# A change to a kernel

A Trainium2 kernel in Tile. Each change is traced through the code before it is run; then its result is given, and at the end why.

## The inputs

From the reference program:

~~~python
D_MODEL = 1024
BATCH = 1
SEQ = 1024
DEPTH = 1
D_MIX = D_MODEL
D_MLSTM = D_MIX // 2
N_MLSTM_HEADS = 4
MLSTM_HEAD_DIM = D_MLSTM // N_MLSTM_HEADS
D_NA = D_MIX - D_MLSTM
N_NA_HEADS = 8
NA_HEAD_DIM = D_NA // N_NA_HEADS
GRID_W = 64
WIN_H_MAX = 8
WIN_W = 16
CHUNK = 128
CONV_W = 3
N_GATE = 4 * N_MLSTM_HEADS
D_FF = 4 * D_MODEL
D_PLE = 256
RMS_EPS = 1e-6
SPLITS = (D_MLSTM, D_MLSTM, D_MLSTM, D_MLSTM, N_GATE, D_NA, D_NA, D_NA)
D_IN_PROJ = sum(SPLITS)
kernel_name = "hybrid_mlstm_natten_block"
_first_inputs = setup_inputs
_narrow_inputs = setup_inputs
~~~

The reference program's inputs, by name, type and shape:

~~~text
x: float32 [1, 1024, 1024]
p: float32 [1, 1, 1024, 256]
norm1_g: float32 [1, 1024]
w_in: float32 [1, 1024, 3600]
conv_w: float32 [1, 3, 1024]
conv_b: float32 [1, 1024]
gate_b: float32 [1, 16]
mlstm_norm_g: float32 [1, 4, 128]
q_norm_g: float32 [1, 8, 64]
k_norm_g: float32 [1, 8, 64]
rpb: float32 [1, 8, 15, 31]
w_out: float32 [1, 1024, 1024]
norm2_g: float32 [1, 1024]
w_ff1: float32 [1, 1024, 4096]
w_ff2: float32 [1, 4096, 1024]
ple_norm_g: float32 [1, 1024]
w_ple_gate: float32 [1, 1024, 1024]
w_ple_up: float32 [1, 256, 1024]
~~~

## The kernel

This version passes the check below. Parts that the changes do not touch are left out, as marked.

~~~python
from contextlib import ExitStack, contextmanager
import numpy as np
import concourse.bacc as _bacc
import concourse.bass as bass
import concourse.tile as tile
from concourse import mybir
from concourse._compat import with_exitstack
from concourse.bass_utils import run_bass_kernel_spmd
F32 = mybir.dt.float32
F32R = mybir.dt.float32r
AF = mybir.ActivationFunctionType
ALU = mybir.AluOpType
PSUM = bass.MemoryType.PSUM
DRAM = bass.MemoryType.DRAM
P = 128
T = 1024
D = 1024
KT = 8
NB0 = 3
LAG = 3
FINI = 2
NV1 = 2
PREP0 = (1, 3, 5)
PREPU = (1, 3, 5)
FILLU = ((1, 1, 1, 1, 1, 1, 0, 0), (0, 1, 0, 1, 0, 1, 0, 1), (1, 0, 1, 0, 1, 0, 1, 0), (1,) * 8)
TBC = (1, 2, 3, 4)
ORD = ('n0', 'm1', 'n1', 'm2', 'n2', 'm3', 'n3', 'm0')
GMC = (0, 2, 3, 4, 5)
FF = 4096
NEG = -1.0e30
EPS = 1e-6
KC0 = (0, 8, 24, 40)
KW = (24, 32, 32, 24)
V_G1, V_G2, V_G3, V_CW, V_CB, V_QG, V_KG, V_NG = 0, 8, 16, 24, 48, 56, 60, 64
NVEC = 68
C_ID, C_TF, C_TB, C_MF, C_MB, C_BLK, C_CM = 0, 128, 256, 384, 512, 640, 768
NCON = 768 + KW[0] + KW[1]
@with_exitstack
def tile_block(ctx, tc, xT, pT, w_in, w_out, w_ff1, w_ff2, w_gate, w_up, vecs, gate_b, rpbp, con,
               outT, dbg=None):
    nc = tc.nc
    dbg = dbg or {}
    V, S, G, TE = nc.vector, nc.scalar, nc.gpsimd, nc.tensor
    def dump(name, ap):
        if name in dbg:
            nc.sync.dma_start(dbg[name], ap)
    cp = ctx.enter_context(tc.tile_pool(name="cp", bufs=1))
    big = ctx.enter_context(tc.tile_pool(name="big", bufs=1))
    wp_ctx = tc.tile_pool(name="wp", bufs=2)
    wp = wp_ctx.__enter__()
    dr = ctx.enter_context(tc.tile_pool(name="dr", bufs=1, space=DRAM))
    pmm = ctx.enter_context(tc.tile_pool(name="pmm", bufs=3, space=PSUM))
    def utile(name):
        return big.tile([P, T], F32R, tag="u", bufs=16, name=name)
    def utile32(name):
        return big.tile([P, T], F32, tag="u", bufs=16, name=name)
    def htile(name, dt=F32):
        return big.tile([P, T], dt, tag="h", bufs=8, name=name)
    def mmps(name):
        return pmm.tile([P, 512], F32, tag="mm", name=name)
    vec = cp.tile([P, NVEC], F32, name="vec")
    x_raw = {}
    def vcol(off, j):
        return vec[:, off + j : off + j + 1]
    cn = cp.tile([P, NCON], F32, name="cn")
    ident = cn[:, C_ID : C_ID + P]
    blk = cn[:, C_BLK : C_BLK + P]
    ones = cp.tile([P, P], F32, name="ones")
    V.memset(ones, 1.0)
    warm = cp.tile([P, 1], F32, name="warm")
    S.activation(warm, ones[:, 0:1], AF.Copy)
    mhalf = cp.tile([P, 64], F32, name="mhalf")
    V.memset(mhalf, -0.5)
    qgs = cp.tile([P, 4], F32, name="qgs")
    Rb = cp.tile([P, T], F32, name="Rb")
    vd = dr.tile([T, 512], F32, name="vd")
    ogd = dr.tile([T, 512], F32, name="ogd")
    nvd = dr.tile([4, 64, 4, 4, P], F32, name="nvd")
    qnd = [dr.tile([P, T], F32, name=f"qnd{t}") for t in range(8)]
    upd = [dr.tile([P, T], F32, name=f"upd{e}") for e in range(8)]
    mqd = [dr.tile([P, T], F32, name=f"mqd{t}") for t in range(8)]
    zd = [dr.tile([P, FF // 256, T], F32, name=f"zd{i}") for i in range(3)]
    zd.append(dr.tile([P, FF // 256, 512], F32, name="zd3"))
    Md = dr.tile([P, P], F32, name="Md")
    rnd = [dr.tile([16, P], F32, name=f"rnd{t}") for t in range(8)]
    tabI = [dr.tile([P, 30 * KW[cb]], F32, name=f"tabI{cb}") for cb in range(2)]
    tabU = [dr.tile([P, 30 * KW[cb]], F32, name=f"tabU{cb}") for cb in range(2)]
    mark = {}
    @contextmanager
    def after(*names):
        with ExitStack() as st:
            for n in names:
                st.enter_context(tc.issue_after(mark[n]))
            yield
    def split(pool, raw, n, tag, name, bufs=None, act_hi=True, lo_eng=None, hl=None):
        hi, lo = hl or [pool.tile([P, n], F32R, tag=tag + x_, name=name + x_, bufs=bufs) for x_ in "hl"]
        if act_hi:
            mark["hi"] = S.activation(hi, raw, AF.Copy).ins
        else:
            V.tensor_copy(hi, raw)
        mark["lo"] = (lo_eng or V).tensor_tensor(lo, raw, hi.bitcast(F32), op=ALU.subtract).ins
        return hi, lo
    def load_w(src, kt, n, name, pool=None, tag="w", act_hi=True, inplace=False):
        pool = pool or wp
        raw = lo = pool.tile([P, kt * n], F32R if inplace else F32, tag=tag + "r", name=name + "r", bufs=3)
        if inplace:
            raw = lo.bitcast(F32)
        mark["ld"] = nc.sync.dma_start(raw.rearrange("p (k n) -> p k n", n=n), src).ins
        hl = (pool.tile([P, kt * n], F32R, tag=tag + "h", name=name + "h"), lo) if inplace else None
        hi, lo = split(pool, raw, kt * n, tag, name, act_hi=act_hi, hl=hl)
        v = lambda t: t.rearrange("p (k n) -> p k n", n=n)
        return v(hi), v(lo)
    def wview(w, k0, k1, c0, c1):
        return w[k0 * P : k1 * P, c0:c1].rearrange("(k p) n -> p k n", p=P)
    def passes(ahi, alo, bhi, blo):
        return ((ahi, bhi), (ahi, blo), (alo, bhi))
    def sumsq_to_rstd(acc, cols, name):
        n = len(cols)
        ps = mmps(name + "ps")
        for i in range(n):
            TE.matmul(ps[:, i : i + 1], acc[:, i * P : (i + 1) * P], ones[:, 0:1], start=True, stop=True)
        ms = cp.tile([P, KT], F32, tag="ms", name=name + "ms", bufs=2)
        mark["ms"] = V.tensor_scalar(ms[:, :n], ps[:, :n], 1.0 / D, EPS, op0=ALU.mult, op1=ALU.add).ins
        rs = cp.tile([P, KT], F32, tag="rs", name=name + "rs", bufs=2)
        mark["rs"] = G.tensor_tensor(rs[:, :n], ms[:, :n], mhalf[:, :n], op=ALU.pow).ins
        return rs
    def bcast_rstd(rs, cols, name, ps_=None):
        for i0 in range(0, len(cols), 4):
            pr = (ps_ or mmps)(f"{name}R{i0}")
            for i in range(i0, i0 + 4):
                TE.transpose(pr[:, (i - i0) * P : (i - i0 + 1) * P], rs[:, i : i + 1].broadcast_to([P, P]), ident)
            S.activation(Rb[:, cols[i0] * P : (cols[i0] + 4) * P], pr, AF.Copy)
    def sw_blocks(j, h1, h2, g1, g2, ta, tb, alloc, B, own, E_=None):
        def block(nm, src, g, E_=V):
            hi, lo = alloc(nm, j)
            if g is None:
                S.activation(hi, src, AF.Copy)
                E_.tensor_tensor(lo, src, hi.bitcast(F32), op=ALU.subtract)
            else:
                S.activation(hi, src, AF.Copy, scale=g)
                V.scalar_tensor_tensor(lo, src, g, hi.bitcast(F32), op0=ALU.mult, op1=ALU.subtract)
            B[nm, j] = hi, lo
        b11, b12, b21, b22 = h1[:, 0:512], h1[:, 512:], h2[:, 0:512], h2[:, 512:]
        d1, t3, t2, t4 = ta[:, 0:512], ta[:, 512:], tb[:, 0:512], tb[:, 512:]
# ... lines 145 to 147 left out
        S.activation(t3, b12, AF.Copy, scale=g1)
        V.scalar_tensor_tensor(t3, b22, g2, t3, op0=ALU.mult, op1=ALU.subtract)
        V.scalar_tensor_tensor(t2, b11, g1, t3, op0=ALU.mult, op1=ALU.add)
# ... lines 151 to 153 left out
        G.tensor_tensor(d1, b12, b11, op=ALU.subtract)
        block("t3", t3, None)
        block("t1", d1, g1)
        V.scalar_tensor_tensor(t4, b21, g2, t2, op0=ALU.mult, op1=ALU.subtract)
        block("t4", t4, None, E_ or V)
    def sw_prep(nm, srcs, s1, E_, mid=None):
        raw = []
        for f in range(2):
            r = wp.tile([P, T], F32, tag="wr", name=f"{nm}_{f}r", bufs=3)
            mark["ld"] = nc.sync.dma_start(r.rearrange("p (k n) -> p k n", n=P), srcs[f]).ins
            raw.append(r)
        a11, a12, a21, a22 = raw[0][:, 0:512], raw[0][:, 512:], raw[1][:, 0:512], raw[1][:, 512:]
        w = {}
        def put(t_, n, names, x_):
            hi, lo = split(wp, t_, n, "w", f"{nm}_{x_}")
            v = lambda y_: y_.rearrange("p (s k n) -> p s k n", k=4, n=P)
            for i, y_ in enumerate(names):
                w[y_] = v(hi)[:, i], v(lo)[:, i]
        put(raw[0], T, ("11", "12"), "a")
        E_.tensor_tensor(s1, a21, a22, op=ALU.add)
        E_.tensor_tensor(a21, a11, a21, op=ALU.subtract)
        E_.tensor_tensor(a11, s1, a11, op=ALU.subtract)
        E_.tensor_tensor(a12, a12, a11, op=ALU.subtract)
# ... lines 177 to 182 left out
        return w
    def sw_prods(nm, w, B, z, part, ps_):
        pss = {}
        def prod(an, bn, js=range(4)):
            ps = pss.get(an)
            if ps is None:
                ps = pss[an] = ps_(f"{nm}_{an}_{bn}")
            elif js[-1] == 3:
                js = (3,)
            for j in js:
                for i, (x_, y_) in enumerate(passes(w[an][0][:, j], w[an][1][:, j], *B[bn, j])):
                    TE.matmul(ps, x_, y_, start=j == 0 and i == 0, stop=j == 3 and i == 2)
            return ps
        def add(o, a, b):
            mark["add"] = V.tensor_tensor(o, a, b, op=ALU.add).ins
        c11, c12, c21, u2 = z[0][:, 0:512], z[0][:, 512:], z[1][:, 0:512], z[1][:, 512:]
# ... lines 199 to 213 left out
    def ps_mix(pool, tag):
        def ps_(name):
            nps[0] += 1
            return mmps(name) if nps[0] % 8 in (5, 6, 7) else pool.tile([P, 512], F32, tag=tag, name=name)
        return ps_
    uhi, ulo = [], []
    gates = cp.tile([P, KT, 16], F32, name="gates")
    gk = {n: cp.tile([P, 64], F32, name=n) for n in ("aa", "MP", "wpv", "wj", "enm")}
    pj_ctx = tc.tile_pool(name="pj", bufs=2)
    pj = pj_ctx.__enter__()
    gbb = pj.tile([P, 16], F32, name="gbb", bufs=1)
    m0p_ctx = tc.tile_pool(name="m0p", bufs=5, space=PSUM)
    m0p = m0p_ctx.__enter__()
    psq = ps_mix(m0p, "m0")
    def tok_proj(c0, nm, evac, steps=None, inplace=False):
        ws = []
        for k in (0, 4):
            ws.append(load_w(wview(w_in, k, k + 4, c0, c0 + 256), 4, 256, f"{nm}_{k}", inplace=inplace))
        return (steps or tok_steps)(ws, nm, evac)
    def tok_steps(ws, nm, evac):
        for j in range(KT):
            js = slice(j * P, (j + 1) * P)
            ps = mmps(f"{nm}p{j}")
            for k in range(KT):
                wh, wl = ws[k // 4]
                for i, (a, b) in enumerate(passes(uhi[k][:, js], ulo[k][:, js], wh[:, k % 4], wl[:, k % 4])):
                    mm = TE.matmul(ps[:, :256], a, b, start=k == 0 and i == 0, stop=k == KT - 1 and i == 2)
            mark["tk"] = mm.ins
            t_ = pj.tile([P, 256], F32, tag="B", name=f"{nm}t{j}", bufs=3)
            evac(t_, ps[:, :256], j)
            yield
    def tok_halves(ws, nm, evac):
        pss = [(mmps(f"{nm}p{j}") if j > 4 else m0p.tile([P, 512], F32, tag="m0", name=f"{nm}p{j}"))[:, :256] for j in range(KT)]
        for k in range(KT):
            wh, wl = ws[k // 4]
            for j in range(KT):
                js = slice(j * P, (j + 1) * P)
                ps = pss[j]
                for i, (a, b) in enumerate(passes(uhi[k][:, js], ulo[k][:, js], wh[:, k % 4], wl[:, k % 4])):
                    TE.matmul(ps, a, b, start=k == 0 and i == 0, stop=k == KT - 1 and i == 2)
                if k == KT - 1:
                    evac(pj.tile([P, 256], F32, tag="B", name=f"{nm}t{j}", bufs=3), ps, j)
            yield
    def proj_o(q, steps=None):
        cs = slice(q * 256, (q + 1) * 256)
        def evac(t_, ps, j):
            S.activation(t_, ps, AF.Copy, scale=rs1[:, j : j + 1])
            nc.sync.dma_start(ogd[j * P : (j + 1) * P, cs], t_)
        return tok_proj(1536 + q * 256, f"o{q}", evac, steps)
    def proj_nv(q, inplace=False):
        def evac(t_, ps, j):
            S.activation(t_, ps, AF.Copy, scale=rs1[:, j : j + 1])
            r = 2 * (j % 2)
            nc.sync.dma_start(nvd[r : r + 2, :, 2 * q : 2 * q + 2, j // 2].rearrange("r c p e -> (r c) p e"),
                              t_.rearrange("t (p e) -> t p e", e=P))
        return tok_proj(3088 + q * 256, f"nv{q}", evac, inplace=inplace)
    with tc.tile_pool(name="m0", bufs=2) as m0:
        acc = wp.tile([P, T], F32, tag="wl", name="acc")
        def g0_weights(interleave):
            hi = m0.tile([P, KT, 272], F32R, tag="tmh", name="g0h")
            lo = m0.tile([P, KT, 272], F32R, tag="tml", name="g0l")
            def put(ks, cs, raw):
                S.activation(hi[:, ks, cs], raw, AF.Copy)
                V.tensor_tensor(lo[:, ks, cs], raw, hi[:, ks, cs].bitcast(F32), op=ALU.subtract)
            for k in range(0, KT, 2):
                raw = wp.tile([P, 2, 256], F32, tag="wr", name=f"g0r{k}", bufs=3)
# ... lines 280 to 283 left out
                if k == 0:
                    raw = wp.tile([P, KT, 16], F32, tag="wr", name="g0rg", bufs=3)
# ... lines 286 to 288 left out
        def load_x(k):
            xr = wp.tile([P, T], F32, tag="wh", name=f"xr{k}")
# ... lines 291 to 296 left out
            else:
                sq = wp.tile([P, T], F32, tag="wl", name=f"sq{k}")
# ... lines 299 to 303 left out
        uph = m0.tile([P, 2, T], F32R, tag="tmh", name="uph")
        upl = m0.tile([P, 2, T], F32R, tag="tml", name="upl")
        for k in range(2):
            prw = wp.tile([P, T], F32, tag="wr", name=f"praw{k}", bufs=3)
            urw = htile("uraw1") if k else wp.tile([P, T], F32, tag="wr", name="uraw0", bufs=3)
            ph = m0.tile([P, T], F32R, tag="uph", name=f"p{k}h")
            pl = m0.tile([P, T], F32R, tag="upl", name=f"p{k}l")
# ... lines 311 to 319 left out
        ups = []
        for e in range(8):
            up = htile(f"up{e}")
            es = slice(e * P, (e + 1) * P)
            for hf in range(2):
                hs = slice(hf * 512, (hf + 1) * 512)
                ps = psq(f"up{e}_{hf}") if e < 4 else m0p.tile([P, 512], F32, tag="m0", name=f"up{e}_{hf}")
# ... lines 327 to 337 left out
        def g0_mm(ps, k, j):
            js = slice(j * P, (j + 1) * P)
            for i, (a, b) in enumerate(passes(uhi[k][:, js], ulo[k][:, js], g0w[0][:, k], g0w[1][:, k])):
                TE.matmul(ps[:, :272], a, b, start=k == 0 and i == 0, stop=k == KT - 1 and i == 2)
        def v_evac(q):
            def evac(t_, ps, j):
                mark["ev"] = S.activation(t_, ps, AF.Copy, scale=rs1[:, j : j + 1]).ins
                nc.sync.dma_start(vd[j * P : (j + 1) * P, q * 256 : (q + 1) * 256], t_)
            return evac
        pss = [m0p.tile([P, 512], F32, tag="m0", name=f"tmp0_{j}") for j in range(5)]
# ... lines 348 to 356 left out
        for j in range(8):
            v_evac(0)(pj.tile([P, 256], F32, tag="B", name=f"v0t{j}", bufs=3), pss[j][:, :256], j)
# ... lines 359 to 361 left out
    def run(it, n=None):
        for i, _ in enumerate(it):
            if n is not None and i == n - 1:
                return
    qk_m, na, B1 = {}, {}, {}
    with tc.tile_pool(name="pq", bufs=1) as pq:
        def t_alloc(nm, j):
            t_ = pq.tile([P, 2, 512], F32R, tag="b", bufs=16, name=f"u{nm}_{j}")
            return t_[:, 0], t_[:, 1]
        def t_blocks(j):
            xs = []
            for s in range(2):
                k = j + 4 * s
                xs.append(htile(f"x{k}"))
                nc.sync.dma_start(xs[s], xT[k * P : (k + 1) * P, :])
                for h_ in range(2):
                    hs = slice(h_ * 512, (h_ + 1) * 512)
                    B1[f"{s + 1}{h_ + 1}", j] = uhi[k][:, hs], ulo[k][:, hs]
            sw_blocks(j, xs[0], xs[1], vcol(V_G1, j), vcol(V_G1, j + 4), htile(f"ta{j}"), htile(f"tb{j}"), t_alloc, B1, False)
        def qk_prep(c):
            pr, na_ = int(ORD[c][1]), ORD[c][0] == "n"
            cols = [(2064 if na_ else 0) + 512 * i + pr * P for i in range(2)]
            s1 = pq.tile([P, 512], F32, tag="s1", name=f"s1q_{c}")
            return sw_prep(f"wq{c}", [wview(w_in, 0, 8, c0, c0 + P) for c0 in cols], s1, V if c == 0 else G)
        def finish_m(h, z, E_):
            for isk in range(2):
                t, r = 2 * h + isk, z[isk]
# ... lines 389 to 400 left out
                else:
                    qk_m[t] = y
        def finish_n(pr, z, E_):
            for isk in range(2):
                t, r = 2 * pr + isk, z[isk]
                E_.tensor_tensor(r, r, Rb, op=ALU.mult)
                nc.sync.dma_start(qnd[t], r)
                sq = htile(f"nsq{t}")
                S.activation(sq, r, AF.Square)
                na[t] = sq
        def na_ssq(t):
            sq = na[t]
            pss = mmps(f"ns{t}")
            for c in range(8):
                TE.matmul(pss[:, c:16:8], sq[:, c * P : (c + 1) * P], blk[:, 0:P:64], start=True, stop=True)
            ms = cp.tile([P, 16], F32, tag="nms", name=f"nms{t}", bufs=2)
            V.tensor_scalar(ms, pss[:, 0:16], 1.0 / 64, EPS, op0=ALU.mult, op1=ALU.add)
            G.tensor_tensor(ms, ms, mhalf[:, 0:16], op=ALU.pow)
            na[t] = ms
        def na_store(t):
            pst = mmps(f"nt{t}")
            TE.transpose(pst[:16, 0:P], na[t], ident)
            rT = pj.tile([P, 256], F32, tag="B", name=f"nrT{t}", bufs=3)[:16, :P]
            V.tensor_copy(rT, pst[:16, 0:P])
            nc.sync.dma_start(rnd[t], rT)
        def tables():
            for cb in range(2):
                kw = KW[cb]
                tu = pq.tile([P, 960], F32, tag="tu", name=f"tu{cb}", bufs=1)[:, : 30 * kw].rearrange("p (a s b) -> p a s b", s=2, b=kw)
# ... lines 430 to 446 left out
        def gate_math():
# ... lines 448 to 498 left out
            MP = gk["MP"]
# ... lines 500 to 512 left out
            MW = sc_[0:P, 896:1024]
# ... lines 514 to 529 left out
            MT_ = pj.tile([P, 256], F32, tag="B", name="MT_", bufs=3)[:, :P]
# ... lines 531 to 545 left out
        def finish_qk(c):
            (finish_m if ORD[c][0] == "m" else finish_n)(int(ORD[c][1]), zs.pop(c), G if c < 7 else V)
        tb = tables()
        def table_step(c):
            if c:
                with after("add", "ld"):
                    next(tb, None)
# ... lines 553 to 580 left out
    m1p_ctx = tc.tile_pool(name="m1p", bufs=1, space=PSUM)
    m1p = m1p_ctx.__enter__()
    with tc.tile_pool(name="m1", bufs=2) as m1:
        heads = {}
        def mlstm_front(h):
# ... lines 586 to 593 left out
            vh = m1.tile([P, 8, 130], F32, tag="vh", name=f"vh{h}")
# ... lines 595 to 597 left out
            for d_ in range(2):
                o = d_ * 32 + h * 8
                row = lambda r_: Md[r_ : r_ + 8, :].rearrange("c l -> (c l)")[None, :].broadcast_to([P, T])
                mb = m1.tile([P, 8, P], F32, tag="mb", name=f"mb{h}_{d_}", bufs=4)
                mbf = mb.rearrange("p c l -> p (c l)")
                nc.sync.dma_start(mbf, row(o))
                w = m1.tile([P, 8, P], F32, tag="qw", name=f"qw{h}_{d_}", bufs=4)
# ... lines 605 to 614 left out
        def mlstm_front2(h):
            y, vh, Es, qw, q, k = heads[h]
            cs = lambda c: slice(c * P, (c + 1) * P)
            kt = m1.tile([P, 8, P], F32, tag="kt", name=f"kt{h}")
            for g in range(2):
                pt = m1p.tile([P, 4, P], F32, tag="t", name=f"pt{h}_{g}")
# ... lines 621 to 623 left out
                pS = m1p.tile([P, 4, P], F32, tag="s", name=f"pS{h}_{g}")
# ... lines 625 to 630 left out
        def mlstm_sweeps(h):
            y, vh, Es, qw, kt = heads.pop(h)
            hh = m1.tile([P, 8, P], F32, tag="hh", name=f"hh{h}", bufs=2)
            ms = m1.tile([P, 8], F32, tag="hms", name=f"hms{h}")
            st = [None, None]
            seen = set()
            for i in range(8):
# ... lines 638 to 642 left out
                for d_ in range(2):
                    o = d_ * 32 + h * 8
                    c = 7 - i if d_ else i
                    C = st[d_]
                    col = slice(o + c, o + c + 1)
                    num = m1p.tile([P, 129], F32, tag="num", name=f"num{h}_{d_}_{c}", bufs=2)
# ... lines 649 to 651 left out
                    if i < 7:
                        wv = m1.tile([P, 129], F32, tag="wv", name=f"wv{h}_{d_}_{c}", bufs=3)
                        G.tensor_scalar(wv, vh[:, c, 0:129], wj[:, col], 1.0, op0=ALU.mult, op1=ALU.mult)
                        kv = m1p.tile([P, 129], F32, tag="kv", name=f"kv{h}_{d_}_{c}", bufs=1)
                        TE.matmul(kv, kt[:, c], wv, start=True, stop=True)
                        Cn = m1.tile([P, 129], F32, tag="C", name=f"C{h}_{d_}_{c}", bufs=4)
# ... lines 658 to 662 left out
                    den = m1.tile([P, 2], F32, tag="den", name=f"den{h}_{d_}_{c}", bufs=4)
# ... lines 664 to 669 left out
                    else:
                        V.scalar_tensor_tensor(hh[:, c], num[:, 0:P], den[:, 1:2], hh[:, c], op0=ALU.mult, op1=ALU.add)
                        sq = m1.tile([P, P], F32, tag="hsq", name=f"hsq{h}_{c}", bufs=2)
                        S.activation(sq, hh[:, c], AF.Square, accum_out=ms[:, c : c + 1])
            V.tensor_scalar(ms, ms, 1.0 / P, EPS, op0=ALU.mult, op1=ALU.add)
            rs = m1.tile([P, 8], F32, tag="hrs", name=f"hrs{h}")
            G.tensor_tensor(rs, ms, mhalf[:, 0:8], op=ALU.pow)
            heads[-1 - h] = y, rs, hh
        def mlstm_finish(h):
            y, rs, hh = heads.pop(-1 - h)
            ogs = m1.tile([P, 8, P], F32, tag="ogs", name=f"ogs{h}", bufs=1)
            nc.sync.dma_start(ogs, ogd[:, h * P : (h + 1) * P].rearrange("(c p) e -> p c e", p=P))
            S.activation(ogs, ogs, AF.Sigmoid)
            for g in range(2):
                pt = m1p.tile([P, 4, P], F32, tag="t", name=f"py{h}_{g}")
# ... lines 685 to 691 left out
        def unit_order(t_, rb):
            v = t_.rearrange("p (b r c i) -> p b c r i", b=2, r=8, c=4)[:, rb]
            return v[:, :, ::-1, ::-1]
        uo = lambda t_: t_.rearrange("p c (r i) -> p c r i", i=16)
        def natten_prep(pr, tl):
            kr, qr = (tl("raw", f"{x_}r{pr}") for x_ in "kq")
            def normed(t, raw):
                rb_ = tl("nrn", f"nr{t // 2}{t % 2}")
                nc.sync.dma_start(rb_, rnd[t].rearrange("(h c) l -> h (c l)", h=2)[:, None, :].broadcast_to([2, 64, T]))
                gcol = vcol(V_KG, pr) if t % 2 else qgs[:, pr : pr + 1]
                V.scalar_tensor_tensor(raw, raw, gcol, rb_, op0=ALU.mult, op1=ALU.mult)
# ... lines 703 to 705 left out
            hp = (slice(0, 64), slice(64, 128))
            def put(d_, src):
                nc.gpsimd.dma_start(d_, src)
            normed(2 * pr + 1, kr)
# ... lines 710 to 731 left out
        def m1tile(kind, name):
            dt = F32 if kind in ("raw", "nrn") else F32R
            if kind in ("kq", "kl", "nrn") or name[:2] == "kr":
                return htile(name, dt)
            t_ = wp.tile([P, T], dt, tag="wr", name=name, bufs=3)
            return [t_.rearrange("p (b c l) -> p b c l", b=2, l=P)[:, rb] for rb in range(2)] if kind == "ql" else t_
# ... lines 738 to 770 left out
    with tc.tile_pool(name="m2", bufs=2) as m2, tc.tile_pool(name="m2p", bufs=2, space=PSUM) as m2p:
        def load_vw(pr):
            vw = m2.tile([P, 4, 4, P], F32, tag="vw", name=f"vw{pr}")
            for cb in range(4):
                nc.sync.dma_start(vw[0 : 4 * KW[cb], cb], nvd[:, KC0[cb] : KC0[cb] + KW[cb], pr])
            return vw
        hres = {}
        CQ = (nc.sync, nc.sync)
        def natten_units(pr, hook):
# ... lines 780 to 783 left out
            for rb in range(2):
                pv = m2p.tile([P, 4, P], F32, tag="pv", name=f"pv{pr}_{rb}", bufs=1)
                for cb in range(4):
# ... lines 787 to 789 left out
                    tab = m2.tile([P, 12, 2, 32], F32, tag="tab", name=f"tab{pr}_{u}", bufs=3)
# ... lines 791 to 802 left out
                    for s in range(2):
                        hp = slice(64 * s, 64 * s + 64)
                        sc = m2p.tile([P, 12, kw], F32, tag="sc", name=f"sc{pr}_{u}_{s}")
# ... lines 806 to 808 left out
                        pc = m2.tile([P, 384], F32, tag="pc", name=f"pc{pr}_{u}_{s}", bufs=4)
                        pb = pc[:, :n]
                        st = m2.tile([P, 4], F32, tag="st", name=f"st{pr}_{u}_{s}", bufs=4)
# ... lines 812 to 816 left out
                        pt = m2p.tile([P, 3, P], F32, tag="pt", name=f"pt{pr}_{u}_{s}")
                        for j in range(3):
                            TE.transpose(pt[: 4 * kw, j], pb[:, j * 4 * kw : (j + 1) * 4 * kw], ident)
                        pT = m2.tile([P, 3, P], F32, tag="pT", name=f"pT{pr}_{u}_{s}", bufs=2)
# ... lines 821 to 836 left out
            dump(f"yb{pr}", ya.bitcast(F32))
        def out_part(e, half, ks, wh, wl, ps_):
            hs = slice(half * 512, (half + 1) * 512)
            ps = ps_(f"op{ks[0]}_{e}_{half}")
            for n, k in enumerate(ks):
                for i, (a, b) in enumerate(passes(wh[:, n], wl[:, n], yhi[k][:, hs], ylo[k][:, hs])):
                    TE.matmul(ps, a, b, start=n == 0 and i == 0, stop=n == len(ks) - 1 and i == 2)
            V.tensor_tensor(hres[e][:, hs], hres[e][:, hs], ps, op=ALU.add)
        def out_w(es, ks):
            return load_w(wview(w_out, ks[0], ks[-1] + 1, es[0] * P, (es[-1] + 1) * P), len(ks), len(es) * P, f"wo{ks[0]}_{es[0]}")
        def out_res(e):
            hres[e] = htile(f"h{e}")
            nc.sync.dma_start(hres[e], xT[e * P : (e + 1) * P, :])
        def out_proj(es, ks, ps_, w=None):
            for e in es:
                if e not in hres:
                    out_res(e)
            w = w or out_w(es, ks)
            for n, e in enumerate(es):
                for half in range(2):
                    out_part(e, half, ks, w[0][:, :, n * P : (n + 1) * P], w[1][:, :, n * P : (n + 1) * P], ps_)
                    yield
        def chain(*its):
            for it in its:
                yield from it
        def m2tile(kind, name):
            if kind == "ql":
                return [m2.tile([P, 4, P], F32R, tag="ql", name=f"{name}_{rb}", bufs=2) for rb in range(2)]
            pr = int(name[2])
            if kind == "kq" and pr in (1, 2):
                return (utile if pr == 1 else lambda n: htile(n, F32R))(name)
            return m2.tile([P, T], F32 if kind in ("raw", "nrn") else F32R, tag={"qh": "kh", "kl": "nrn"}.get(kind, kind), name=name, bufs={"raw": 2, "kq": 4}.get(kind, 1))
# ... lines 869 to 880 left out
            def hook(u):
                if pr < 3 and u in PREPU:
                    next(pre)
                    if u == PREPU[-1]:
                        vws[pr + 1] = load_vw(pr + 1)
                for _ in range(FILLU[pr][u]):
                    next(fills, None)
# ... lines 888 to 890 left out
    NC_ = FF // 256
    NB = 17
    ffp_ctx = tc.tile_pool(name="ffp", bufs=5, space=PSUM)
    ffp = ffp_ctx.__enter__()
    ps_ = ps_mix(ffp, "ff")
    with tc.tile_pool(name="ff1", bufs=1) as ff1:
        B = {}
        acc2 = utile32("acc2")
        sqs = []
        def sq_acc(acc, src):
            sqs.append(sqs[-2] if len(sqs) > 1 else utile32(f"sq2_{len(sqs)}"))
            S.activation(sqs[-1], src, AF.Square)
            G.tensor_tensor(acc, acc, sqs[-1], op=ALU.add)
        def b_alloc(nm, j):
            if len(B) < NB:
                t_ = ff1.tile([P, 2, 512], F32R, tag="b", bufs=NB, name=f"b{nm}_{j}")
            else:
                t_ = utile(f"b{nm}_{j}").rearrange("p (a b) -> p a b", a=2)
            return t_[:, 0], t_[:, 1]
        def blocks(j):
            h1, h2 = hres[j], hres[j + 4]
            tmp = utile32 if j > 1 else lambda n: wp.tile([P, T], F32, tag="wr", name=n, bufs=3)
            sw_blocks(j, h1, h2, vcol(V_G2, j), vcol(V_G2, j + 4), tmp(f"ta{j}_"), tmp(f"tb{j}_"), b_alloc, B, True, G if j < 3 else V)
        def squares(ks):
            for k in ks:
                if k == 0:
                    S.activation(acc2, hres[k], AF.Square)
                else:
                    sq_acc(acc2, hres[k])
        def prep(c, mid=None):
            s1 = ff1.tile([P, 512], F32, tag="s1", name=f"s1_{c}")
            return sw_prep(f"w1_{c}", [wview(w_ff1, 0, 8, (2 * c + f) * P, (2 * c + f + 1) * P) for f in range(2)],
                           s1, V if c < 2 else G, mid)
        def ff2_early(c):
            return zsplit(utile32(f"zr2_{c}"), utile(f"zh2_{c}"), utile(f"zl2_{c}"), zd[2][:, c]), w2_blocks(2, c)
        zt = {}
        PQ = nc.sync
        sk, dv = {}, []
        def w2raw(i, c, rows, e0, e1, pool, tag, bufs):
            raw = pool.tile([P, T], F32, tag=tag, name=f"w2r{i}_{c}", bufs=bufs)
            n = e1 - e0
            for s, f in enumerate(rows):
                nc.sync.dma_start(raw[:, s * n : (s + 1) * n], w_ff2[f * P : (f + 1) * P, e0:e1])
            return raw
        def w2_blocks(i, c):
            wr = wp, "wr", 3
            if i == 0:
# ... lines 938 to 946 left out
                hl = wp.tile([P, T], F32R, tag="wh", name=f"w2h0_{c}"), wp.tile([P, T], F32R, tag="wl", name=f"w2l0_{c}")
# ... lines 948 to 958 left out
            return split(wp, src, T, "w", f"w2_{i}_{c}")
        def zsplit(raw, hi, lo, src):
            nc.sync.dma_start(raw, src)
            S.activation(hi, raw, AF.Copy)
            dv.append(V.tensor_tensor(lo, raw, hi.bitcast(F32), op=ALU.subtract).ins)
            return hi, lo
        def products(c, w, part):
            if part != 1:
                zt[c] = utile32(f"z{c}_0"), utile32(f"z{c}_1")
            sw_prods(f"p{c}", w, B, zt[c], part, ps_)
        def finish(c):
            z = zt.pop(c)
            for z_ in z:
                V.scalar_tensor_tensor(z_, z_, 0.0, Rb, op0=ALU.max, op1=ALU.mult)
                S.activation(z_, z_, AF.Square)
            b11, b12, b21, b22 = z[0][:, 0:512], z[0][:, 512:], z[1][:, 0:512], z[1][:, 512:]
            tz = utile32(f"tz{c}")
            t3, t2 = tz[:, 0:512], tz[:, 512:]
            def put(i, s, src):
                (PQ if (i, s) in ((0, 1), (1, 1), (1, 0), (3, 0)) else nc.scalar).dma_start(zd[i][:, c, s * 512 : (s + 1) * 512], src)
            put(2, 1, b11)
            put(2, 0, b21)
            put(0, 0, b22)
            G.tensor_tensor(t3, b22, b12, op=ALU.subtract)
            G.tensor_tensor(t2, t3, b11, op=ALU.add)
            put(0, 1, t2)
            put(1, 1, t3)
            G.tensor_tensor(b12, b12, b11, op=ALU.subtract)
            put(1, 0, b12)
            G.tensor_tensor(b21, b21, t2, op=ALU.subtract)
            put(3, 0, b21)
        run(out_proj(range(4), (7,), ps_))
        w4, w5 = (out_w((e,), range(8)) for e in (4, 5))
        run(out_proj((4,), range(8), ps_, w4))
        blocks(0)
        run(out_proj((5,), range(8), ps_, w5))
        w4 = out_w((6, 7), range(4))
        w5 = out_w((6, 7), range(4, 8))
        run(out_proj((6, 7), range(4), ps_, w4))
        blocks(1)
        last = out_proj((6, 7), range(4, 8), ps_, w5)
        run(last, 2)
        squares((0, 4))
# ... lines 1002 to 1006 left out
        squares((2, 6))
        with after("hi"):
            squares((3, 7))
        for e in range(8):
            dump(f"h1_{e}", hres[e])
        for c in range(NC_):
            if c:
# ... lines 1014 to 1018 left out
            if c == 1:
                bcast_rstd(rs2, range(KT), "n2")
                finish(0)
            if c:
                products(c, w, 1)
            else:
                rs2 = sumsq_to_rstd(acc2, range(KT), "n2")
            if c + 1 < NC_:
                w = prep(c + 1)
# ... lines 1028 to 1031 left out
    with tc.tile_pool(name="ff2", bufs=2) as ff2:
        acc3, hg3 = {}, {}
        ADD = {"P1": ((0, 0), (0, 1), (1, 0), (1, 1)), "P2": ((0, 0),), "P3": ((0, 1),), "P4": ((1, 0),),
               "P5": ((0, 1), (1, 1)), "P6": ((0, 1), (1, 0), (1, 1)), "P7": ((1, 0), (1, 1))}
        def zload(i, c):
            t_ = [ff2.tile([P, T], dt, tag=x_, name=f"{x_}{i}_{c}") for x_, dt in (("zr", F32), ("zh", F32R), ("zl", F32R))]
            return zsplit(*t_, zd[i][:, 2 * c : 2 * c + 2].rearrange("p c t -> p (c t)") if i == 3 else zd[i][:, c])
        def step(i, c):
            with tc.issue_after(dv[-LAG]):
                return zload(i, c), w2_blocks(i, c)
        ev = []
        def ff2_sweep(i, nxt, names, ops, between, nadd):
            ps = {(n, e): ps_(f"f2_{n}_{e}") for n in names for e in range(4)}
            nst = NC_ // 2 if i == 3 else NC_
            for c in range(nst):
                (zh, zl), (wh, wl) = ops[c] if c < len(ops) else step(i, c)
                for s in range(2):
                    ss = slice(s * 512, (s + 1) * 512)
                    n = names[s % len(names)]
                    st, sp = c == 0 and (s == 0 or len(names) == 2), c == nst - 1 and (s == 1 or len(names) == 2)
                    for e in range(4):
                        es = slice(s * 512 + e * P, s * 512 + (e + 1) * P)
                        for k, (a, b) in enumerate(passes(wh[:, es], wl[:, es], zh[:, ss], zl[:, ss])):
                            pe_last = TE.matmul(ps[n, e], a, b, start=st and k == 0, stop=sp and k == 2)
                for _ in range(min(nadd, len(ev))):
                    add_h(*ev.pop(0))
                for f_, *a_ in between.get(c, ()):
                    f_(*a_)
            ops = [step(nxt, 0)] if nxt is not None else None
            for k, n in enumerate(names):
                for e in range(4):
                    src = ps[n, e]
                    if len(ADD[n]) > 1:
                        src = ff2.tile([P, 512], F32, tag=("gp", "up", "sq", "acc")[e], name=f"ev{n}_{e}")
                        S.activation(src, ps[n, e], AF.Copy)
                        ev.extend((t, r, e, src) for r, t in ADD[n])
                    else:
                        add_h(ADD[n][0][1], ADD[n][0][0], e, src)
            ev.sort(key=lambda a_: -a_[0])
            return ops, pe_last
        def add_h(t, r, e, src):
            o = hres[4 * r + e][:, t * 512 : (t + 1) * 512]
            V.tensor_tensor(o, o, src, op=ALU.add)
        def norm_half(hf, e0=0, e1=8):
            hs = slice(hf * 512, (hf + 1) * 512)
            if e0 == 0:
                acc3[hf] = ff2.tile([P, 512], F32, tag="acc", name=f"acc3_{hf}")
            for e in range(e0, e1):
                t_ = utile(f"hg3_{hf}_{e}").rearrange("p (a b) -> p a b", a=2)
                src, g = hres[e][:, hs], vcol(V_G3, e)
                S.activation(t_[:, 0], src, AF.Copy, scale=g)
                V.scalar_tensor_tensor(t_[:, 1], src, g, t_[:, 0].bitcast(F32), op0=ALU.mult, op1=ALU.subtract)
                hg3[hf, e] = t_
                if e == 0:
                    S.activation(acc3[hf], src, AF.Square)
                else:
                    sq = ff2.tile([P, 512], F32, tag="sq", name=f"sq3_{hf}_{e}")
                    S.activation(sq, src, AF.Square)
                    G.tensor_tensor(acc3[hf], acc3[hf], sq, op=ALU.add)
        gw = {}
        def gate_w(e):
            src, nm = wview(w_gate, 0, 8, e * P, (e + 1) * P), f"wg{e}"
            raw = wp.tile([P, T], F32, tag="wr", name=nm + "r", bufs=3)
            nc.sync.dma_start(raw.rearrange("p (k n) -> p k n", n=P), src)
            hl = split(wp, raw, T, "w", nm) if e < 2 else split(ff2, raw, T, "z", nm) if e < 4 else split(ff2, raw, T, "g", nm, bufs=4)
            gw[e] = [t_.rearrange("p (k n) -> p k n", n=P) for t_ in hl]
        def gate_mm(e, hf):
            ps = ps_(f"g{hf}_{e}")
            for k in range(KT):
                b = hg3[hf, k]
                for i, (x_, y_) in enumerate(passes(gw[e][0][:, k], gw[e][1][:, k], b[:, 0], b[:, 1])):
                    TE.matmul(ps, x_, y_, start=k == 0 and i == 0, stop=k == KT - 1 and i == 2)
            return ps
        def gate_evac(e, hf, ps):
            hs = slice(hf * 512, (hf + 1) * 512)
            up = ff2.tile([P, 512], F32, tag="up", name=f"up{hf}_{e}")
            nc.sync.dma_start(up, upd[e][:, hs])
            t_ = ff2.tile([P, 512], F32, tag="gp", name=f"gp{hf}_{e}")
            V.tensor_tensor(t_, ps, Rb[:, hs], op=ALU.mult)
            S.activation(t_, t_, AF.Sigmoid)
            V.tensor_tensor(t_, t_, up, op=ALU.mult)
            V.tensor_tensor(hres[e][:, hs], hres[e][:, hs], t_, op=ALU.add)
            nc.sync.dma_start(outT[e * P : (e + 1) * P, hs], hres[e][:, hs])
        GE = (4, 5, 6, 7, 2, 3, 0, 1)
        op, _ = ff2_sweep(2, 0, ("P2", "P1"), pre, {}, 0)
        op, _ = ff2_sweep(0, 1, ("P3", "P6"), op, {}, 2)
        op, _ = ff2_sweep(1, 3, ("P5", "P7"), op, {}, 1)
        between = {c: [] for c in range(8)}
        for n, e in enumerate(GE[:4]):
            between[NB0 + n] += [(norm_half, 1, 2 * n, 2 * n + 2), (gate_w, e)]
        _, pe_last = ff2_sweep(3, None, ("P4",), op, between, 4)
        for e in range(8):
            dump(f"h2_{e}", hres[e])
        for e in GE[4:]:
            gate_w(e)
        for hf in (1, 0):
            cols = range(hf * 4, hf * 4 + 4)
            rs3 = pending = None
            for n, e in enumerate(GE):
                with tc.issue_after(pe_last.ins):
                    ps = gate_mm(e, hf)
                if n == 0:
                    rs3 = sumsq_to_rstd(acc3[hf], cols, f"n3_{hf}")
                    pending = ps
                    continue
                if n == 1:
                    bcast_rstd(rs3, cols, f"n3_{hf}")
                    gate_evac(GE[0], hf, pending)
                    if hf == 1:
                        norm_half(0)
                gate_evac(e, hf, ps)
    ffp_ctx.__exit__(None, None, None)
    wp_ctx.__exit__(None, None, None)
def _constants():
    i = np.arange(P)
    c = np.zeros((P, NCON), np.float32)
    c[:, C_ID : C_ID + P] = np.eye(P)
    c[:, C_TF : C_TF + P] = i[:, None] <= i[None, :]
    c[:, C_TB : C_TB + P] = i[:, None] >= i[None, :]
    c[:, C_MF : C_MF + P] = np.where(i[:, None] <= i[None, :], 0.0, -NEG)
    c[:, C_MB : C_MB + P] = np.where(i[:, None] >= i[None, :], 0.0, -NEG)
    c[:, C_BLK : C_BLK + P] = i[:, None] // 64 == i[None, :] // 64
    o = C_CM
    for b in range(2):
        cb = np.where(i < 64, b, 3 - b)
        col = 16 * cb + 15 - i % 16
        start = np.clip(col - 8, 0, 48)[:, None]
        kc = np.array(KC0)[cb][:, None] + np.arange(KW[b])[None, :]
        c[:, o : o + KW[b]] = np.where((kc >= start) & (kc < start + 16), 0.0, NEG)
        o += KW[b]
    return c
def _pack(x, p, norm1_g, w_in, conv_w, conv_b, gate_b, mlstm_norm_g, q_norm_g, k_norm_g, rpb,
          w_out, norm2_g, w_ff1, w_ff2, ple_norm_g, w_ple_gate, w_ple_up):
    a = lambda t: np.asarray(t)
    cols = lambda t: a(t).reshape(-1, P).T
    vecs = np.concatenate(
        [cols(norm1_g), cols(norm2_g), cols(ple_norm_g),
         a(conv_w)[0].reshape(3, 8, P).transpose(2, 1, 0).reshape(P, 24),
         cols(conv_b), cols(q_norm_g), cols(k_norm_g), cols(mlstm_norm_g)], axis=1)
    C = np.ascontiguousarray
    return {
        "xT": C(a(x)[0].T), "pT": C(a(p)[0, 0].T), "w_in": C(a(w_in)[0]), "w_out": C(a(w_out)[0]),
        "w_ff1": C(a(w_ff1)[0]), "w_ff2": C(a(w_ff2)[0]), "w_gate": C(a(w_ple_gate)[0]),
        "w_up": C(a(w_ple_up)[0]), "vecs": C(vecs), "gate_b": C(a(gate_b).reshape(1, 16)),
        "rpbp": C(np.pad(a(rpb)[0], ((0, 0), (0, 0), (8, 8)))), "con": _constants(),
    }
def kernel(**inputs):
    arrays = _pack(**inputs)
    nc = _bacc.Bacc("TRN2", target_bir_lowering=False, num_devices=1)
    aps = [
        nc.dram_tensor(n, v.shape, mybir.dt.from_np(v.dtype), kind="ExternalInput").ap()
        for n, v in arrays.items()
    ]
    outT = nc.dram_tensor("outT", (D, T), F32, kind="ExternalOutput").ap()
    with tile.TileContext(nc) as tc:
        tile_block(tc, *aps, outT)
    r = run_bass_kernel_spmd(nc, [arrays], core_ids=[0])
    return np.ascontiguousarray(r.results[0]["outT"].T)[None]
~~~

## The check

Each version is built for the chip and then run in the instruction-level simulator with its race detector on. The run must end, and the outputs must be finite and agree with the reference within bounds. A version can fail by a data race, a semaphore race, a deadlock, NaN or inf, wrong values, a read of memory that it has not written, or a refusal by the build. The simulator fills memory that was never written with NaN and refuses most reads of bytes that still belong to an earlier tile. Tile gives a tile its slot at its first write; tiles of one tag take their slots in the order in which the code first writes them, while other ready work may be reordered; a deadlock over slots is found when the kernel is built.

## Change 1, to the kernel above

~~~diff
--- before.py
+++ after.py
@@ -20,8 +20,8 @@
 LAG = 3
 FINI = 2
 NV1 = 2
-PREP0 = (1, 3, 5)
-PREPU = (1, 3, 5)
+PREP0 = (0, 1, 2)
+PREPU = (1, 2, 4)
 FILLU = ((1, 1, 1, 1, 1, 1, 0, 0), (0, 1, 0, 1, 0, 1, 0, 1), (1, 0, 1, 0, 1, 0, 1, 0), (1,) * 8)
 TBC = (1, 2, 3, 4)
 ORD = ('n0', 'm1', 'n1', 'm2', 'n2', 'm3', 'n3', 'm0')
@@ -1030,7 +1030,7 @@
             if c:
                 finish(c)
     with tc.tile_pool(name="ff2", bufs=2) as ff2:
-        acc3, hg3 = {}, {}
+        acc3 = {}
         ADD = {"P1": ((0, 0), (0, 1), (1, 0), (1, 1)), "P2": ((0, 0),), "P3": ((0, 1),), "P4": ((1, 0),),
                "P5": ((0, 1), (1, 1)), "P6": ((0, 1), (1, 0), (1, 1)), "P7": ((1, 0), (1, 1))}
         def zload(i, c):
@@ -1072,74 +1072,144 @@
         def add_h(t, r, e, src):
             o = hres[4 * r + e][:, t * 512 : (t + 1) * 512]
             V.tensor_tensor(o, o, src, op=ALU.add)
-        def norm_half(hf, e0=0, e1=8):
-            hs = slice(hf * 512, (hf + 1) * 512)
-            if e0 == 0:
-                acc3[hf] = ff2.tile([P, 512], F32, tag="acc", name=f"acc3_{hf}")
-            for e in range(e0, e1):
-                t_ = utile(f"hg3_{hf}_{e}").rearrange("p (a b) -> p a b", a=2)
-                src, g = hres[e][:, hs], vcol(V_G3, e)
-                S.activation(t_[:, 0], src, AF.Copy, scale=g)
-                V.scalar_tensor_tensor(t_[:, 1], src, g, t_[:, 0].bitcast(F32), op0=ALU.mult, op1=ALU.subtract)
-                hg3[hf, e] = t_
-                if e == 0:
-                    S.activation(acc3[hf], src, AF.Square)
-                else:
-                    sq = ff2.tile([P, 512], F32, tag="sq", name=f"sq3_{hf}_{e}")
-                    S.activation(sq, src, AF.Square)
-                    G.tensor_tensor(acc3[hf], acc3[hf], sq, op=ALU.add)
-        gw = {}
-        def gate_w(e):
-            src, nm = wview(w_gate, 0, 8, e * P, (e + 1) * P), f"wg{e}"
-            raw = wp.tile([P, T], F32, tag="wr", name=nm + "r", bufs=3)
-            nc.sync.dma_start(raw.rearrange("p (k n) -> p k n", n=P), src)
-            hl = split(wp, raw, T, "w", nm) if e < 2 else split(ff2, raw, T, "z", nm) if e < 4 else split(ff2, raw, T, "g", nm, bufs=4)
-            gw[e] = [t_.rearrange("p (k n) -> p k n", n=P) for t_ in hl]
-        def gate_mm(e, hf):
-            ps = ps_(f"g{hf}_{e}")
-            for k in range(KT):
-                b = hg3[hf, k]
-                for i, (x_, y_) in enumerate(passes(gw[e][0][:, k], gw[e][1][:, k], b[:, 0], b[:, 1])):
-                    TE.matmul(ps, x_, y_, start=k == 0 and i == 0, stop=k == KT - 1 and i == 2)
+        GB, t2s = {}, {}
+        half = lambda r, t, j: hres[4 * r + j][:, t * 512 : (t + 1) * 512]
+        def f512(tag, name):
+            return ff2.tile([P, 512], F32, tag=tag, name=name)
+        def g_block(nm, j, tile_, src, g, E_):
+            t_ = tile_(f"g{nm}_{j}").rearrange("p (a b) -> p a b", a=2)
+            hi, lo = t_[:, 0], t_[:, 1]
+            if g is None:
+                S.activation(hi, src, AF.Copy)
+                E_.tensor_tensor(lo, src, hi.bitcast(F32), op=ALU.subtract)
+            else:
+                S.activation(hi, src, AF.Copy, scale=g)
+                V.scalar_tensor_tensor(lo, src, g, hi.bitcast(F32), op0=ALU.mult, op1=ALU.subtract)
+            GB[nm, j] = hi, lo
+        def f2tile(tag, bufs=2):
+            return lambda n: ff2.tile([P, T], F32R, tag=tag, name=n, bufs=bufs)
+        def sumsq3(r, t, j):
+            if t not in acc3:
+                acc3[t] = f512("acc", f"acc3_{t}")
+                S.activation(acc3[t], half(r, t, j), AF.Square)
+            else:
+                sq = f512("up", f"sq3_{t}_{r}_{j}")
+                S.activation(sq, half(r, t, j), AF.Square)
+                G.tensor_tensor(acc3[t], acc3[t], sq, op=ALU.add)
+        def g_pre(j):
+            g1, g2 = vcol(V_G3, j), vcol(V_G3, j + 4)
+            b11, b12, b22 = half(0, 0, j), half(0, 1, j), half(1, 1, j)
+            if j % 2 == 0:
+                t2s[j // 2] = ff2.tile([P, T], F32, tag="gl", name=f"t2s{j}", bufs=4)
+            t2 = t2s[j // 2][:, j % 2 * 512 : j % 2 * 512 + 512]
+            t3, d1 = f512("gp", f"gt3_{j}"), f512("gp", f"gd1_{j}")
+            g_block("11", j, utile, b11, g1, V)
+            S.activation(t3, b12, AF.Copy, scale=g1)
+            V.scalar_tensor_tensor(t3, b22, g2, t3, op0=ALU.mult, op1=ALU.subtract)
+            V.scalar_tensor_tensor(t2, b11, g1, t3, op0=ALU.mult, op1=ALU.add)
+            G.tensor_tensor(d1, b12, b11, op=ALU.subtract)
+            g_block("t2", j, utile, t2, None, G)
+            g_block("22", j, utile, b22, g2, V)
+            g_block("t3", j, utile, t3, None, V)
+            g_block("t1", j, f2tile("gh", 4), d1, g1, V)
+        def g_post(j):
+            g2, b21 = vcol(V_G3, j + 4), half(1, 0, j)
+            t2 = t2s[j // 2][:, j % 2 * 512 : j % 2 * 512 + 512]
+            g_block("21", j, f2tile("zr" if j % 2 else "zh"), b21, g2, V)
+            V.scalar_tensor_tensor(t2, b21, g2, t2, op0=ALU.mult, op1=ALU.subtract)
+            g_block("t4", j, f2tile("gl", 4), t2, None, V)
+        def g_prep(c):
+            raw = []
+            for f in range(2):
+                r = wp.tile([P, T], F32, tag="wr", name=f"wg{c}_{f}r", bufs=3)
+                nc.sync.dma_start(r.rearrange("p (k n) -> p k n", n=P), wview(w_gate, 0, 8, (2 * c + f) * P, (2 * c + f + 1) * P))
+                raw.append(r)
+            a11, a12, a21, a22 = raw[0][:, 0:512], raw[0][:, 512:], raw[1][:, 0:512], raw[1][:, 512:]
+            s1 = wp.tile([P, T], F32, tag="wr", name=f"wg{c}s", bufs=3)[:, 0:512]
+            w = {}
+            def put(x_, *parts):
+                hi, lo = (wp.tile([P, T], F32R, tag="w" + y_, name=f"wg{c}{x_}{y_}") for y_ in "hl")
+                for i, (nm, src, fn) in enumerate(parts):
+                    h_, l_ = hi[:, i * 512 : i * 512 + 512], lo[:, i * 512 : i * 512 + 512]
+                    fn()
+                    S.activation(h_, src, AF.Copy)
+                    V.tensor_tensor(l_, src, h_.bitcast(F32), op=ALU.subtract)
+                    w[nm] = [y_.rearrange("p (k n) -> p k n", n=P) for y_ in (h_, l_)]
+            sub = lambda o, x_, y_: lambda: G.tensor_tensor(o, x_, y_, op=ALU.subtract)
+            nop = lambda: None
+            def s23():
+                G.tensor_tensor(s1, a21, a22, op=ALU.add)
+                sub(a21, a11, a21)()
+                sub(a11, s1, a11)()
+            put("a", ("11", a11, nop), ("s2", a11, s23))
+            put("b", ("s4", a11, sub(a11, a12, a11)), ("s3", a21, nop))
+            put("c", ("s1", s1, nop), ("12", a12, nop))
+            put("d", ("22", a22, nop))
+            return w
+        def g_prod(c, w, an, bn):
+            ps = ps_(f"g{c}_{an}")
+            for j in range(4):
+                for i, (x_, y_) in enumerate(passes(w[an][0][:, j], w[an][1][:, j], *GB[bn, j])):
+                    TE.matmul(ps, x_, y_, start=j == 0 and i == 0, stop=j == 3 and i == 2)
             return ps
-        def gate_evac(e, hf, ps):
-            hs = slice(hf * 512, (hf + 1) * 512)
-            up = ff2.tile([P, 512], F32, tag="up", name=f"up{hf}_{e}")
-            nc.sync.dma_start(up, upd[e][:, hs])
-            t_ = ff2.tile([P, 512], F32, tag="gp", name=f"gp{hf}_{e}")
-            V.tensor_tensor(t_, ps, Rb[:, hs], op=ALU.mult)
-            S.activation(t_, t_, AF.Sigmoid)
-            V.tensor_tensor(t_, t_, up, op=ALU.mult)
-            V.tensor_tensor(hres[e][:, hs], hres[e][:, hs], t_, op=ALU.add)
+        zg = {}
+        def g_first(c, w):
+            c11, c12, u2, c22 = zg[c] = [f512(t_, f"z{t_}{c}") for t_ in ("gp", "up", "sq", "acc")]
+            add = lambda o, x_, y_: V.tensor_tensor(o, x_, y_, op=ALU.add)
+            p1 = g_prod(c, w, "11", "11")
+            S.activation(c11, p1, AF.Copy)
+            S.activation(u2, p1, AF.Copy)
+            add(u2, u2, g_prod(c, w, "s2", "t2"))
+            add(c12, u2, g_prod(c, w, "s4", "22"))
+            add(u2, u2, g_prod(c, w, "s3", "t3"))
+            p5 = g_prod(c, w, "s1", "t1")
+            add(c12, c12, p5)
+            add(c22, u2, p5)
+        def g_last(c, w, ups):
+            c11, c12, u2, c22 = zg.pop(c)
+            g_evac(c12, 2 * c, 1, ups)
+            g_evac(c22, 2 * c + 1, 1, ups)
+            V.tensor_tensor(c11, c11, g_prod(c, w, "12", "21"), op=ALU.add)
+            g_evac(c11, 2 * c, 0, ups)
+            V.tensor_tensor(u2, u2, g_prod(c, w, "22", "t4"), op=ALU.add)
+            g_evac(u2, 2 * c + 1, 0, ups)
+        def g_evac(z, e, t, ups):
+            hs = slice(t * 512, (t + 1) * 512)
+            E_ = V if e > 5 or t == 0 else G
+            V.tensor_tensor(z, z, Rb[:, hs], op=ALU.mult)
+            S.activation(z, z, AF.Sigmoid)
+            E_.tensor_tensor(z, z, ups[e % 2][:, hs], op=ALU.mult)
+            E_.tensor_tensor(hres[e][:, hs], hres[e][:, hs], z, op=ALU.add)
             nc.sync.dma_start(outT[e * P : (e + 1) * P, hs], hres[e][:, hs])
-        GE = (4, 5, 6, 7, 2, 3, 0, 1)
         op, _ = ff2_sweep(2, 0, ("P2", "P1"), pre, {}, 0)
         op, _ = ff2_sweep(0, 1, ("P3", "P6"), op, {}, 2)
         op, _ = ff2_sweep(1, 3, ("P5", "P7"), op, {}, 1)
         between = {c: [] for c in range(8)}
-        for n, e in enumerate(GE[:4]):
-            between[NB0 + n] += [(norm_half, 1, 2 * n, 2 * n + 2), (gate_w, e)]
+        for n in range(4):
+            between[NB0 + n] += [(g_pre, n)] + [(sumsq3, r, t, n) for r, t in ((0, 1), (1, 1), (0, 0))]
         _, pe_last = ff2_sweep(3, None, ("P4",), op, between, 4)
         for e in range(8):
             dump(f"h2_{e}", hres[e])
-        for e in GE[4:]:
-            gate_w(e)
-        for hf in (1, 0):
-            cols = range(hf * 4, hf * 4 + 4)
-            rs3 = pending = None
-            for n, e in enumerate(GE):
+        w = g_prep(0)
+        for c in range(4):
+            if c == 0:
                 with tc.issue_after(pe_last.ins):
-                    ps = gate_mm(e, hf)
-                if n == 0:
-                    rs3 = sumsq_to_rstd(acc3[hf], cols, f"n3_{hf}")
-                    pending = ps
-                    continue
-                if n == 1:
-                    bcast_rstd(rs3, cols, f"n3_{hf}")
-                    gate_evac(GE[0], hf, pending)
-                    if hf == 1:
-                        norm_half(0)
-                gate_evac(e, hf, ps)
+                    g_first(c, w)
+                for j in range(4):
+                    g_post(j)
+                    sumsq3(1, 0, j)
+                for t in (1, 0):
+                    cols = range(t * 4, t * 4 + 4)
+                    bcast_rstd(sumsq_to_rstd(acc3[t], cols, f"n3_{t}"), cols, f"n3_{t}")
+            else:
+                g_first(c, w)
+            ups = []
+            for e in (2 * c, 2 * c + 1):
+                ups.append(ff2.tile([P, T], F32, tag="zl", name=f"upg{e}"))
+                nc.sync.dma_start(ups[-1], upd[e])
+            g_last(c, w, ups)
+            if c < 3:
+                w = g_prep(c + 1)
     ffp_ctx.__exit__(None, None, None)
     wp_ctx.__exit__(None, None, None)
 def _constants():
~~~

### Trace

1. The diff in order.
 - `PREP0` becomes (0, 1, 2) and `PREPU` becomes (1, 2, 4). These move the points where natten preparation advances and where `load_vw` is called.
 - `acc3, hg3` becomes `acc3`.
 - `norm_half`, `gate_w`, `gate_mm`, `gate_evac` and `GE` go away.
 - `half`, `f512`, `g_block`, `f2tile`, `sumsq3`, `g_pre`, `g_post`, `g_prep`, `g_prod`, `g_first`, `g_last` and `g_evac` arrive. They use tags u (16 slots), gp, up, sq, acc, zr, zh, zl (2 each), gh and gl (4 each), wr (3), wh and wl (2), and PSUM through `ps_`.
 - `between` now carries `g_pre(n)` and three `sumsq3` calls at c = 3 to 6.
 - The tail becomes four rounds of `g_first`, `g_last` and `g_prep`.

2. `PREPU`. In `hook`, `if u == PREPU[-1]: vws[pr + 1] = load_vw(pr + 1)` still runs three `next(pre)` calls per pair, at u = 1, 2, 4, and the load comes with the third. `PREP0` is used in left-out lines, and the body of `natten_prep` is partly left out. Nothing is concluded from those; the count of three entries is unchanged in both tuples.

3. Is every residual half final when `g_pre` reads it? It reads halves (0,0), (0,1) and (1,1).
 - Sweep 2 queues P1, 4 x 4 = 16 adds, drained two per step in sweep 0 by c = 7.
 - P6 queues 12, drained one per step in sweep 1.
 - P5 and P7 queue 8 + 8 = 16, drained four per step in sweep 3, so the last four are issued at c = 3.
 - The drain loop stands before `for f_, *a_ in between.get(c, ())`, so at c = 3 all sixteen precede `g_pre(0)`.
 - P4 changes only `((1, 0),)`, which `g_pre` does not read. `g_post` reads `half(1, 0, j)` after the sweep's direct `add_h`.

 The values are right.

4. Tag u. `g_pre` passes `utile` for 11, t2, 22 and t3, which is 4 x 4 = 16 tiles for 16 slots. Nothing else in the printed tail takes u; the `pre` operands in u end with sweep 2. This fits exactly.

5. Tags gh, zh and zr. t1 takes four gh tiles in four slots. Block 21 takes zh for j = 0, 2 and zr for j = 1, 3, two tiles in two slots each, once the sweep's z operands are released. No shortage there.

6. Tag acc. `acc3[1]` and `acc3[0]` hold both slots. `c22` of round 0 is first written by `add(c22, u2, p5)`, coded before `sumsq_to_rstd` reads either sum. Does this block? The first write needs a slot, and `acc3[1]` frees after its `TE.matmul(ps[:, i : i + 1], acc[...` reads. Those reads need only earlier sums and an mm bank; they do not need `c22`. Other ready work may be issued ahead of the blocked add. Meanwhile `p5` holds one bank of the eight. No cycle comes from this tag taken alone.

7. Tag up. `c12` holds one of two slots while `sumsq3(1, 0, j)` writes four `sq3` tiles. Each is released after its `G.tensor_tensor`, so one free slot serves all four in turn. Slots come from a free pool, so `c12` does not obstruct a rotation.

8. Tag gl, with 4 slots. Who takes them?
 - `t2s[j // 2] = ff2.tile([P, T], F32, tag="gl", ... bufs=4)` runs at j = 0 and j = 2, giving two tiles: t2s[0] (columns for j = 0, 1) and t2s[1] (columns for j = 2, 3).
 - `g_block("t4", j, f2tile("gl", 4), t2, None, V)` in `g_post` adds one [P, T] tile per j, four in all.

 Six tiles pass through four slots, so releases decide.

9. Run `g_post` by hand on tag gl, starting with t2s[0] and t2s[1] live (2 of 4).
 - j = 0: t4_0 takes the third slot. t2s[0] is still needed by j = 1.
 - j = 1: t4_1 takes the fourth slot. Its hi and lo reads, `S.activation(hi, src, AF.Copy)` and `E_.tensor_tensor(lo, src, ...)`, are the last uses of t2s[0], which is then released.
 - j = 2: t4_2 takes t2s[0]'s slot. Live now: t2s[1], t4_0, t4_1, t4_2, which is 4 of 4.
 - j = 3: t4_3 needs a slot for its first write, `S.activation(hi, src, AF.Copy)`, whose `src` is the second half of t2s[1].

10. Can any of the four be released before that write?
 - t2s[1]: its release depends on all its accessors, and t4_3's own hi and lo instructions are accessors. They cannot be issued until t4_3 has a slot.
 - t4_0 to t4_2: `GB["t4", j]` is read by `g_prod(c, w, "22", "t4")` in `g_last` for c = 0 to 3. Round 0's product accumulates j = 0 to 3 and stops at j = 3, so it cannot finish without t4_3; rounds 2 and 3 read t4_0 to t4_2 again, and their weights need the `wh` and `wl` slots that the d pairs of rounds 0 and 1 keep until their j = 3 matmuls with t4_3.

 The cycle closes: t4_3 waits for t2s[1] or an earlier t4, and each of those waits for t4_3. Reordering cannot help, since first writes of one tag follow code order and every release lies behind the blocked write.

11. Could the two halves of t2s[1] be separate tiles? No: `if j % 2 == 0` allocates once per pair, and j = 3 slices `j % 2 * 512` of the same tile. Could lo, or a different tag, absorb t4_3? No: `g_block` makes one tile from `tile_`, which is gl.

12. Remaining places. In `g_prep`, two raws and `s1` fill wr exactly. Four `put` pairs rotate through two wh and two wl slots as products consume 11, s2, s4 and s3, which precede the reads of c and d; no cycle. In `g_evac`, G touches only z, `ups` and `hres`, all SBUF, and PSUM sources are read by V or S, which respects the rule in the Trainium skill's PSUM page that GpSimd cannot access PSUM. In `g_first`, each add has one PSUM input.

13. Weighing: the gl shortage is certain on every schedule and is met when slots are assigned at build time, before any value is computed. The acc and up tags come out without a cycle of their own. The forecast is a slot deadlock at t4_3, found when the kernel is built.

Verdict before the run: it deadlocks (chance of passing: 3 in 100).

### Result

The version deadlocked.

~~~text
DeadlockException: Deadlock detected!
Tile gt4_3_11542 (needed by I-11543, InstActivation from kernel.py::1083) is waiting for a slot of tag 'gl' of pool 'ff2' (bufs=4); all of that tag's slots are held by gt4_0_11512, gt4_1_11522, gt4_2_11532, t2s2_11262.
Tile wg2ah_11794 (needed by I-11796, InstActivation from kernel.py::1135) is waiting for a slot of tag 'wh' of pool 'wp' (bufs=2); all of that tag's slots are held by wg0dh_11428, wg1dh_11657.
Tile wg3_0r_11948 (needed by I-11949, InstDMACopy from kernel.py::1125) is waiting for a slot of tag 'wr' of pool 'wp' (bufs=3); all of that tag's slots are held by wg2_0r_11789, wg2_1r_11791, wg2s_11793.
Tile upg4_11896 (needed by I-11897, InstDMACopy from kernel.py::1209) is waiting for a slot of tag 'zl' of pool 'ff2' (bufs=2); all of that tag's slots are held by upg1_11580, upg3_11739.
If the tiles on a line above must be live at the same time, raise bufs= for their tag or give some of them another tag.
  line 1256, in kernel: with tile.TileContext(nc) as tc:
~~~

## Trying a fix

Steps 9 and 10 found this fault: `gt4_3` waits for `gl` while `gt4_0`, `gt4_1`, `gt4_2` and `t2s2` hold its 4 slots. The waits of `wg2ah`, `wg3_0r` and `upg4` follow from it. `t2s2` needs a slot outside `gl` that frees before the `upg` tiles need it.

~~~diff
--- before.py
+++ after.py
@@ -1101,5 +1101,5 @@
             b11, b12, b22 = half(0, 0, j), half(0, 1, j), half(1, 1, j)
             if j % 2 == 0:
-                t2s[j // 2] = ff2.tile([P, T], F32, tag="gl", name=f"t2s{j}", bufs=4)
+                t2s[j // 2] = ff2.tile([P, T], F32, tag=("gl", "zl")[j // 2], name=f"t2s{j}", bufs=(4, 2)[j // 2])
             t2 = t2s[j // 2][:, j % 2 * 512 : j % 2 * 512 + 512]
             t3, d1 = f512("gp", f"gt3_{j}"), f512("gp", f"gd1_{j}")
~~~

`t2s0` is released by `t4_1`, so the four `t4` tiles fit `gl`. `t2s2` takes one of two `zl` slots at c = 5. Sweep steps 6 and 7 then rotate through the other, each waiting only for earlier matmuls. `upg1` waits for `g_post(3)`, which needs no `upg`. No space is added. The message shows other tags reaching round 2, so a hidden deadlock is unlikely; wrong values or a race remain small risks. Chance of passing: 88 in 100.

The patched version passed the check.

The run confirms that the build finds slots for every tile and that the outputs agree; it was not run on a chip. The patch cures the fault for the check: `t2s2` no longer holds a `gl` slot, and the change stays whole. In exchange, at sweep steps 6 and 7 one `zl` slot is left for the low parts. A fifth `gl` slot would also do, if 4 KiB more per partition fits.

## Why change 1 failed

The rule, from the code and the message: a tile whose first write reads an occupant of its own full tag never gets a slot when every other occupant is kept for readers that also wait for that tile, directly or through other slots.

Before the change, `gl` took the four low parts of `gate_w` for e = 4 to 7, through `split(ff2, raw, T, "g", nm, bufs=4)`. Their sources lay in `wr`, so none of these first writes read a tile of its own tag.

On a chip. The build stops while the instructions are being ordered, so no program exists and nothing reaches a chip.

The trace in hindsight. Steps 8 to 11 decided it: six tiles through four slots, with the holders that the message prints (the trace's t2s[1] is `t2s2` there).

Step 5's count of two tiles in two slots each for zh and zr holds, as j = 0, 2 and j = 1, 3. Step 3's count of sixteen adds drained four per step by c = 3 also holds.

The failing run confirms the gl forecast. Its message lists no line for acc, up or u, in keeping with steps 4, 6 and 7. Step 2 met left-out lines and concluded nothing from them. The failing version computed no values; the patched version did, and passed, so its new slot hid no second fault that the check sees.

To carry over. When a change puts both a source tile and the tile computed from it into one tag, run the slots to the last trip and check that a slot is free before the first write that reads the source, above all when one source tile packs two trips.
